# A change to a kernel

A Trainium2 kernel in raw Bass. Each change is traced through the code before it is run; then its result is given, and at the end why.

## The inputs

From the reference program:

~~~python
D_MODEL = 1024
BATCH = 1
SEQ = 256
DEPTH = 1
N_META = 16
CHUNK = 64
N_PAD = CHUNK - N_META
GLA_HEADS = 4
GLA_DK = 128
GLA_DV = 256
GLA_KEY = GLA_HEADS * GLA_DK
GLA_VAL = GLA_HEADS * GLA_DV
GATE_RANK = 16
GATE_TAU = 16.0
SSM_WIDTH = D_MODEL
SSM_GROUP = 16
SSM_GROUPS = SSM_WIDTH // SSM_GROUP
SSM_STATE = 64
D_FF = 4 * D_MODEL
EPS = 1e-6
Q_END = GLA_KEY
K_END = Q_END + GLA_KEY
V_END = K_END + GLA_VAL
R_END = V_END + GLA_VAL
A_END = R_END + GATE_RANK
U_END = A_END + SSM_WIDTH
G1_END = U_END + D_MODEL
IN_WIDTH = G1_END + D_MODEL
MEM_LEN = 256
M_HEADS = 4
M_DV = D_MODEL // 8
M_DQK = M_DV // 2
M_CONV = 4
M_CHUNK = 64
A_HEADS = 8
A_KV_HEADS = 2
A_DH = 64
WINDOW = 128
A_BLOCK = 128
X_HEADS = 4
X_DH = D_MODEL // X_HEADS
P_HEADS = 8
P_NKEYS = 128
P_EXPERTS = P_NKEYS * P_NKEYS
P_KEY_DIM = 128
P_TOPK = 16
P_TOKEN_BLOCK = 128
P_IN = sum(IN_SIZES)
MIX_WIDTH = M_HEADS * M_DV + A_HEADS * A_DH
_drawn_inputs = setup_inputs
def setup_inputs(seed=0):
    out = dict(first_inputs(seed))
    for name, value in second_inputs(seed + 1).items():
        if name != "x":
            out[name + "_2"] = value
    return out
def setup_inputs(seed=0):
    import zlib
    import numpy as np
    out = dict(_drawn_inputs(seed))
    spreads = {}
    factors = {'a_re': 8.0,
     'b_re': 3.515,
     'b_im': 3.522,
     'c_re': 3.534,
     'c_im': 3.562,
     'b_glu': 4.306,
     'g_mix_2': 7.583,
     'conv_b_2': 8.0,
     'b_igate_2': 200.0,
     'g_mhead_2': 8.0,
     'sinks_2': 8.0,
     'g_cross_2': 8.0,
     'g_mem_2': 8.0,
     'g_ffn_2': 8.0,
     'w_pq_2': 6.686,
     'sub_keys1_2': 6.816,
     'sub_keys2_2': 6.85,
     'expert_down_2': 7.399,
     'expert_up_2': 6.68,
     'g_final_2': 23.064}
    for name, (base, spread) in spreads.items():
        noise = np.random.default_rng([zlib.crc32(name.encode()), seed]).standard_normal(out[name].shape)
        drawn = base * np.exp(spread * noise) if base else spread * noise
        out[name] = __import__('jax').numpy.asarray(drawn.astype(out[name].dtype))
    for name, factor in factors.items():
        out[name] = (out[name] * factor).astype(out[name].dtype)
    return out
~~~

## The kernel

This version passes the check below. Parts that the changes do not touch are left out, as marked.

~~~python
from contextlib import ExitStack
import numpy as np
import concourse.bass as bass
from concourse import mybir
F32 = mybir.dt.float32
I32 = mybir.dt.int32
U32 = mybir.dt.uint32
ALU = mybir.AluOpType
ACT = mybir.ActivationFunctionType
AX = mybir.AxisListType
P = 128
D = 1024
KT = D // P
# ... lines 14 to 16 left out
T2 = SEQ
CW = 256
RING = 4
# ... lines 20 to 28 left out
BEFORE = [EARLY + EVEN * ((p + 1) // 2) + ODD * (p // 2) for p in range(17)]
KEYS = BEFORE[16] + 44
MH, MQK, MV = 4, 64, 128
AH, AKV, ADH = 8, 2, 64
XH, XD = 4, 256
PH, PK, PTOP, PEXP = 8, 128, 16, 128 * 128
STEPS = [([0, 1, 2, 3], [1, 3]), ([4, 5, 6, 7], [5, 6, 7]), ([8, 9, 10, 11], [9, 11]), ([12, 13, 14, 15], [13, 15])]
STEPS0 = [(rows, []) for rows, _ in STEPS]
STEPS1 = STEPS[:2] + [([8, 9], [9]), ([10, 11], [11]), ([12], [12]), ([13], [13]), ([14], [14]), ([15], [])]
# ... lines 38 to 44 stand in the diff
MAXNEG = -3.0e38
COLS = {}
_n = 0
for _name, _w in [("g_mix_pre", 8), ("g_mix_post", 8), ("g_ffn_pre", 8), ("g_ffn_post", 8), ("b_gate", 4),
                  ("gla_norm_g", 8), ("d_skip", 8), ("b_glu", 16), ("g_mix_2", 8), ("conv_w_2", 16),
                  ("conv_b_2", 4), ("g_mhead_2", 4), ("g_cross_2", 8), ("g_mem_2", 8), ("g_ffn_2", 8),
                  ("b_igate_2", 1), ("b_fgate_2", 1), ("sinks_2", 8), ("g_final_2", 8)]:
    COLS[_name] = (_n, _w)
    _n += _w
NCOLS = _n
STREAM = [("u", 4), ("qk", 4), ("v", 4), ("r", 4), ("zg", 4), ("zs", 4), ("w_glu", 8), ("w_o_gla", 4),
          ("w_out", 4), ("xk0", 2), ("w_ff1", 16), ("w_ff2", 16), ("xk1", 2), ("mqk_mo", 4),
          ("aq", 2), ("mv", 2), ("xva", 3), ("w_out_2", 4), ("xvb", 1), ("xq", 4), ("pq", 5)]
FIRST = {}
_n = 0
for _name, _w in STREAM:
    FIRST[_name] = _n
    _n += _w
NCHUNK = _n
def layout(x):
# ... lines 65 to 77 left out
    g = {"u": u, "qk": np.concatenate([q, k], 1), "r": r, "zg": zg, "zs": zs, "v": v, "w_glu": x["w_glu"][0],
# ... lines 79 to 81 left out
         "aq": aqp, "mv": mv, "w_out_2": wo2, "xq": x["w_xq_2"][0],
         "pq": np.concatenate([x["w_pq_2"][0][:, CW:5 * CW], x["w_pq_2"][0][:, 7 * CW:]], 1)}
    fm = lambda m: m.reshape(-1, KT, P).transpose(2, 1, 0)
    table = np.zeros((P, NCOLS), np.float32)
    for name, (at, n) in COLS.items():
# ... lines 87 to 89 left out
        elif name in ("b_igate_2", "b_fgate_2"):
            table[0:P:32, at] = v0
        elif name == "sinks_2":
# ... lines 93 to 108 left out
    out = {
# ... lines 110 to 120 left out
        "pq5": chunks(x["w_pq_2"][0][:, 5 * CW:6 * CW])[0],
# ... lines 122 to 125 left out
def build(nc, a):
    ctx = ExitStack()
    def sb(name, shape, dt=F32):
        return ctx.enter_context(nc.sbuf_tensor(name, shape, dt))
    def sem(name):
        return ctx.enter_context(nc.semaphore(name))
    ring = sb("ring", [P, RING, KT, CW])
    feat = sb("feat", [P, 10, 8, T1])
    H, XN, SQ, UU, YS, QK, RR, ZG, ZS, EX = (feat[:, i] for i in range(10))
    FFH = feat[:, 3:7].rearrange("p s k t -> p (s k) t")[:, :, 0:T2]
# ... lines 136 to 145 left out
    epsc = sb("epsc", [P, 1])
# ... lines 147 to 181 left out
    psD = ctx.enter_context(nc.psum_tensor("psD", [P, 4, 512], F32))
    psB = ctx.enter_context(nc.psum_tensor("psB", [P, 2, 512], F32))
    psY = ctx.enter_context(nc.psum_tensor("psY", [P, 512], F32))
    psN = ctx.enter_context(nc.psum_tensor("psN", [P, 512], F32))
    s_w = [sem(f"s_w{j}") for j in range(RING)]
    s_chunk = sem("s_chunk")
# ... lines 188 to 226 left out
    def root_act(i):
# ... lines 228 to 230 left out
        (nc.scalar.activation(RT[:, 0, 0:T2], psN[:, 0:T2], ACT.Sqrt, bias=epsc[:, 0:1], scale=1.0 / D)
# ... lines 232 to 234 left out
    def memory_squares_act():
        nc.scalar.wait_ge(s_mem, 16)
# ... lines 237 to 268 left out
    def norm0_act():
# ... lines 270 to 275 left out
        nc.scalar.activation(RT[:, 0, 0:T1], psN[:, 0:T1], ACT.Sqrt, bias=epsc[:, 0:1], scale=1.0 / D).then_inc(s_rt, 1)
# ... lines 277 to 312 left out
    def add_dve(name):
        for j in range(4):
            c, v = FIRST[name] + j, slice(2 * j, 2 * j + 2)
            nc.vector.wait_ge(s_chunk, c + 1)
            (nc.vector.tensor_tensor(H2[:, v], H2[:, v], psD[:, 2 * (c % 2):2 * (c % 2) + 2, 0:T2], ALU.add)
             .then_inc(s_dev, 1))
    def dense_pe(first, n, x, T, hook=None):
        def body(it):
            for j in range(RING):
                slot, b = (first + j) % RING, 2 * ((first + j) % 2)
                nc.tensor.wait_ge(s_w[slot], ((first + j) // RING + it + 1) * 16)
                if first + j >= 2:
                    nc.tensor.wait_ge(s_dev, first + j - 1 + RING * it)
                for m in range(2):
                    for k in range(KT):
                        mm = nc.tensor.matmul(psD[:, b + m, 0:T], ring[:, slot, k, m * P:(m + 1) * P],
                                              x[:, k], start=(k == 0), stop=(k == KT - 1))
                mm.then_inc(s_chunk, 1)
# ... lines 331 to 333 left out
    def one_act(first, j, T, out):
        nc.scalar.wait_ge(s_chunk, first + j + 1)
        out(0, j, psD[:, 2 * (j % 2):2 * (j % 2) + 2, 0:T]).then_inc(s_dev, 1)
    def dense_act(first, n, T, out):
        def body(it):
            for j in range(RING):
                b = 2 * ((first + j) % 2)
                nc.scalar.wait_ge(s_chunk, first + j + 1 + RING * it)
                out(it, j, psD[:, b:b + 2, 0:T]).then_inc(s_dev, 1)
# ... lines 343 to 352 left out
    def s5_param_dve(link):
# ... lines 354 to 417 left out
        for half in range(2):
# ... lines 419 to 421 left out
            f = psB[:, :, :].rearrange("p b (q c n) -> p (b q) c n", q=2, c=2)
# ... lines 423 to 440 left out
    def s5_expand_pe(half):
# ... lines 442 to 445 left out
        for i in range(4):
            mm = nc.tensor.matmul(psB[:, i // 2, (i % 2) * 256:(i % 2) * 256 + 256],
# ... lines 448 to 475 left out
        nc.scalar.activation(half(COS, g), PROD, ACT.Identity, scale=-2.0, bias=1.0).then_inc(s_tab, 1)
        nc.scalar.wait_ge(s_tab, g + 1)
    BUB = [psD[:, 2:4, 0:T1], psB[:, :, 0:T1]]
# ... lines 479 to 492 left out
    YB = [psY, psN]
# ... lines 494 to 564 left out
    def gate_low_pe():
        nc.tensor.wait_ge(s_small, 32)
        for k in range(KT):
            r = 32 * (k % 4)
            mm = nc.tensor.matmul(psY[r:r + 32, 0:T1], walow[:, k, :], XN[:, k], start=(k < 4), stop=(k >= 4),
                                  tile_position=(0, r), skip_group_check=True)
        mm.then_inc(s_al, 1)
    def gate_up_pe(h):
        if h >= 2:
            nc.tensor.wait_ge(s_gzc, h - 1)
        (nc.tensor.matmul((psY, psN)[h % 2][:, 0:T1], wgu[:, h * P:(h + 1) * P], alow[:, :], start=True, stop=True)
         .then_inc(s_gz, 1))
    def gate_low_act():
        nc.scalar.wait_ge(s_al, 1)
        nc.scalar.activation(alow[:, :], psY[:, 0:T1], ACT.Identity).then_inc(s_alc, 1)
    def gate_up_act(h):
        nc.scalar.wait_ge(s_gz, h + 1)
        (nc.scalar.activation(LZ[:, h], (psY, psN)[h % 2][:, 0:T1], ACT.Identity, bias=col("b_gate", h))
# ... lines 583 to 626 left out
    KTB = [psB[:, 0], psB[:, 1], psY]
    SCB = [psN, psB[:, 0], psB[:, 1]]
# ... lines 629 to 647 left out
    def gla_state_pe(c):
# ... lines 649 to 655 left out
        for h in range(GH):
            mm = nc.tensor.matmul(psB[:, h // 2, (h % 2) * GDV:(h % 2) * GDV + GDV],
# ... lines 658 to 660 left out
    def gla_dve_a(link):
# ... lines 662 to 672 left out
        for c in range(4):
            nc.vector.wait_ge(s_u, c + 1)
            if c == 0:
                ins = nc.vector.tensor_copy(GS[:, 0].rearrange("p (b h) v -> p b (h v)", b=2), psB[:, :, :])
            else:
                nc.vector.wait_ge(s_st, c)
                for h in range(GH):
                    ins = nc.vector.scalar_tensor_tensor(
                        out=GS[:, c, h], in0=GS[:, c - 1, h], scalar=GE[:, h, ends[c]:ends[c] + 1],
                        in1=psB[:, h // 2, (h % 2) * GDV:(h % 2) * GDV + GDV], op0=ALU.mult, op1=ALU.add)
            ins.then_inc(s_st, 1)
    def gla_out_pe(g):
# ... lines 685 to 688 left out
        for h in range(GH):
            for m in range(2):
                i = 2 * h + m
                o = psB[:, i // 4, (i % 4) * P:(i % 4) * P + n]
# ... lines 693 to 701 left out
    def gla_out_act(g):
        t0, n = TOK1[g]
        nc.scalar.wait_ge(s_o, g)
        src = psB[:, :, :].rearrange("p b (i t) -> p (b i) t", t=P)[:, :, 0:n]
# ... lines 706 to 708 left out
    def gla_root_act():
        for h in range(GH):
            nc.scalar.wait_ge(s_hms, h + 1)
            (nc.scalar.activation(GA[:, h, 0:T2], (psB[:, 0], psB[:, 1], psY, psN)[h][:, 0:T2], ACT.Sqrt,
                                  bias=epsc[:, 0:1], scale=1.0 / GDV).then_inc(s_hrt, 1))
    def gla_pe_norm():
        nc.tensor.wait_ge(s_sqa, 2)
        for h in range(GH):
            (nc.tensor.matmul((psB[:, 0], psB[:, 1], psY, psN)[h][:, 0:T2], ones[:, :], SQ[:, 2 * h, 0:T2], start=True,
# ... lines 718 to 739 left out
    def fill(n):
        for i in range(filled[0], filled[0] + n):
# ... lines 742 to 753 left out
            slot = c % RING
            if e == 0:
                nc.tensor.wait_ge(s_w[slot], (c // RING + 1) * 16)
# ... lines 757 to 759 left out
            if name == "v":
# ... lines 761 to 764 left out
                if g:
                    mm = nc.tensor.matmul(psD[:, 0, (g == 2) * CW:(g == 2) * CW + CW], XN[:, k, t0:t0 + w],
                                          ring[:, slot, k, :], start=(k == 0), stop=(k == KT - 1), skip_group_check=True)
                else:
                    r = 32 * (k % 4)
                    mm = nc.tensor.matmul(psD[r:r + 32, 1, 0:CW], XN[:, k, 0:32], ring[:, slot, k, :], start=(k < 4),
                                          stop=(k >= 4), tile_position=(0, r), skip_group_check=True)
            else:
# ... lines 773 to 776 left out
                mm = nc.tensor.matmul(psD[:, m, 0:x.shape[2]], ring[:, slot, k, m * P:(m + 1) * P], x[:, k],
# ... lines 778 to 780 left out
            if e == CALLS[at_] - 1:
                mm.then_inc(s_chunk, 1)
# ... lines 783 to 791 left out
    def drain(upto):
        for i in range(drained[0], upto):
# ... lines 794 to 799 left out
            else:
                nc.scalar.wait_ge(s_chunk, c + 1)
            if name == "v" and m == 0:
                dst, src = VT[:, 1:3, j * CW:(j + 1) * CW], psD[:, 0, :].rearrange("p (g n) -> p g n", g=2)
            elif name == "v":
                dst, src = VT[:, 0, j * CW:(j + 1) * CW], psD[:, 1, 0:CW]
            else:
                d = {"u": UU, "qk": QK, "r": RRB, "zg": ZGB, "zs": ZSB}[name]
                dst, src = d[:, 2 * j + m], psD[:, m, 0:d.shape[2]]
# ... lines 809 to 812 left out
    def chunk_pe(first, j, x, T, fresh=None, ready=None, clear=None, mid=None, place=KT):
        c = first + j
        home, signal, value = HOME.get(c, (ring[:, c % RING], s_w[c % RING], (c // RING + 1) * 16))
        nc.tensor.wait_ge(signal, value)
        if c >= 2:
            nc.tensor.wait_ge(s_dev, clear or c - 1)
        for m in range(2):
            for k in range(KT):
                if ready and m == 0:
                    ready(k)
                if fresh and m == 0:
                    nc.tensor.wait_ge(s_xn, KT * (fresh - 1) + k + 1)
                if mid and m * KT + k == place:
                    mid()
                mm = nc.tensor.matmul(psD[:, 2 * (c % 2) + m, 0:T], home[:, k, m * P:(m + 1) * P],
                                      x[:, k], start=(k == 0), stop=(k == KT - 1))
        mm.then_inc(s_chunk, 1)
    def evac(dst, func, base=0, T=T1):
        return lambda it, j, ps: nc.scalar.activation(dst[:, bass.ds(2 * j + 8 * it, 2), 0:T] if not isinstance(it, int)
# ... lines 832 to 834 left out
    def glu_half(i, only=None):
# ... lines 836 to 839 left out
        for k in range(KT) if only is None else (only,):
            mm = nc.tensor.matmul(psD[:, 2 * (c % 2) + m, 0:T2], ring[:, c % RING, k, m * P:(m + 1) * P], YSB[:, k],
                                  start=(k == 0), stop=(k == KT - 1))
        if m and k == KT - 1:
            mm.then_inc(s_chunk, 1)
    def glu_act(j):
        c = FIRST["w_glu"] + j
        nc.scalar.wait_ge(s_chunk, c + 1)
        for m in range(2):
            i = 2 * j + m
            dst = (UUB, EXB)[i // 8][:, i % 8]
            ins = nc.scalar.activation(dst, psD[:, 2 * (c % 2) + m, 0:T2], (ACT.Identity, ACT.Sigmoid)[i // 8],
                                       bias=col("b_glu", i))
        ins.then_inc(s_dev, 1)
    def ff2_pe(x, T):
        first = FIRST["w_ff2"]
        for mg in range(4):
            for kg in range(RING):
# ... lines 858 to 863 left out
                for m in range(2):
                    for k in range(KT):
                        mm = nc.tensor.matmul(psD[:, 2 * (mg % 2) + m, 0:T], ring[:, c % RING, k, m * P:(m + 1) * P],
                                              x[:, KT * kg + k], start=(kg == 0 and k == 0),
                                              stop=(kg == RING - 1 and k == KT - 1), skip_group_check=True)
                mm.then_inc(s_chunk, 1)
    def ff2_act(dst, T):
        for mg in range(4):
            nc.scalar.wait_ge(s_chunk, FIRST["w_ff2"] + 4 * mg + 4)
            ps = psD[:, 2 * (mg % 2):2 * (mg % 2) + 2, 0:T]
# ... lines 874 to 876 left out
    XN2 = XN[:, :, 0:T2]
# ... lines 878 to 890 left out
    PQ0, PQ5, PQ6 = (whole(v) for v in (SQ.rearrange("p k t -> p (k t)"), H.rearrange("p k t -> p (k t)"), small))
# ... lines 892 to 901 left out
    SELG = carve([2, MH, 32])
# ... lines 903 to 913 left out
    QH = feat[:, 3:5].rearrange("p s k t -> p (s k) t")[:, :, 0:T2]
    SCO = feat[:, 5:7].rearrange("p s k t -> p (s k t)")[:, 0:4096].rearrange("p (t x n) -> p t x n", t=2, x=16)
    XTOK, ACC = (feat[:, i].rearrange("p k t -> p (k t)")[:, 0:2 * D].rearrange("p (t d) -> p t d", t=2)
# ... lines 917 to 934 left out
    GM = carve([1])
    DIAG = carve([NT, P])
    ACB = VT[:, 2]
    QH0, SCO0, SCOH = carve([2, P]), carve([2, PK]), carve([2, PK])
    AD, COEF = QH0[:, 0, 0:PTOP], SCO0[:, 0, 0:PTOP]
    GFIN = [psD[:, i] for i in range(2)]
    FS = carve([2, 4])
    F7 = carve([2, 4])
# ... lines 943 to 949 stand in the diff
    XPT = soon[4].rearrange("p (n b t) -> p n b t", n=4, b=4)
    assert at[0] <= ARENA and FIRST["pq"] % RING == 0
    assert len(GPAIR) == PTOP
    (s_mem, s_kv, s_c2, s_if, s_ifl, s_conv, s_silu, s_mrow, s_acol, s_acs, s_rb, s_dt, s_de, s_ms2, s_pt,
     s_num, s_hm, s_hsq, s_hs, s_hr, s_cat, s_akv, s_aks, s_ws, s_wsb, s_wmx, s_wex, s_wpn, s_wt, s_wtc, s_wo_,
     s_woc) = (sem(n) for n in (
         "s_mem", "s_kv", "s_c2", "s_if", "s_ifl", "s_conv", "s_silu", "s_mrow", "s_acol", "s_acs", "s_rb",
         "s_dt", "s_de", "s_ms2", "s_pt", "s_num", "s_hm", "s_hsq", "s_hs", "s_hr", "s_cat", "s_akv", "s_aks",
         "s_ws", "s_wsb", "s_wmx", "s_wex", "s_wpn", "s_wt", "s_wtc", "s_wo_", "s_woc"))
    s_ha, s_vh, s_vev = sem("s_ha"), sem("s_vh"), sem("s_vev")
    def tok_pe(first, j, x, mid=None):
# ... lines 961 to 963 left out
        for g in range(2):
            for k in range(KT):
                mm = nc.tensor.matmul(psD[:, 2 * (c % 2) + g, 0:CW], x[:, k, g * P:(g + 1) * P], ring[:, c % RING, k, :],
                                      start=(k == 0), stop=(k == KT - 1))
            if g == 0 and mid:
                mid()
        mm.then_inc(s_chunk, 1)
    def tok_act(first, j, dst):
        c = first + j
        nc.scalar.wait_ge(s_chunk, c + 1)
        (nc.scalar.activation(dst, psD[:, 2 * (c % 2):2 * (c % 2) + 2, 0:CW], ACT.Identity).then_inc(s_dev, 1))
    def pair_act(first, j, dst, func=ACT.Identity):
        c = first + j
        nc.scalar.wait_ge(s_chunk, c + 1)
        (nc.scalar.activation(dst, psD[:, 2 * (c % 2):2 * (c % 2) + 2, 0:T2], func).then_inc(s_dev, 1))
    def small2_pe():
        nc.tensor.wait_ge(s_kv, 32)
        for k in range(KT):
            r = 32 * (k % 4)
            mm = nc.tensor.matmul(psY[r:r + 32, 0:T2], wif[:, k, :], XN2[:, k], start=(k < 4), stop=(k >= 4),
                                  tile_position=(0, r), skip_group_check=True)
        mm.then_inc(s_if, 1)
        for k in range(KT):
            mm = nc.tensor.matmul(psB[:, 0, 0:T2], WKV[:, k, 0:P], XN2[:, k], start=(k == 0), stop=(k == KT - 1))
        nc.tensor.wait_ge(s_c2, 1)
        nc.tensor.wait_ge(s_aks, 1)
        for i in range(2):
            mm = nc.tensor.matmul(psY[:, i * T2:(i + 1) * T2], SELG[:, i].rearrange("p h x -> p (h x)"), GPART, start=True, stop=True)
        mm.then_inc(s_if, 1)
        for g in range(2):
            for k in range(KT):
                mm = nc.tensor.matmul(psB[:, 1, g * P:(g + 1) * P], XN2[:, k, g * P:(g + 1) * P], WKV[:, k, P:2 * P],
                                      start=(k == 0), stop=(k == KT - 1))
        mm.then_inc(s_akv, 1)
    def small2_act(link):
        nc.scalar.wait_ge(s_if, 1)
        nc.scalar.activation(GPART, psY[:, 0:T2], ACT.Identity).then_inc(s_aks, 1)
        nc.scalar.wait_ge(s_if, 2)
        r = ROWS
        nc.scalar.activation(r[:, 3], psY[:, 0:T2], ACT.Identity, bias=col("b_igate_2", 0))
        link(nc.scalar.activation(r[:, 4], psY[:, T2:2 * T2], ACT.Identity, bias=col("b_fgate_2", 0)))
# ... lines 1005 to 1008 left out
        nc.scalar.activation(AK, psB[:, 0, 0:T2], ACT.Identity)
        nc.scalar.activation(AV[:, :, :], psB[:, 1, 0:2 * P].rearrange("p (g n) -> p g n", g=2),
# ... lines 1011 to 1024 left out
    def mrows_dve(link):
# ... lines 1026 to 1035 left out
        (nc.vector.tensor_copy(ACOL.rearrange("p s h -> p (s h)"),
                               psY[:, 0:2 * P].rearrange("p (n x) -> p n x", x=32)[:, :, 0]).then_inc(s_acs, 1))
    RB = [psB[:, 0], psB[:, 1], psY[:, :], psN[:, :]]
    def mturn_pe():
        nc.tensor.wait_ge(s_mrow, 1)
        nc.tensor.wait_ge(s_ifl, 1)
        for s in range(2):
            mm = nc.tensor.transpose(psY[:, s * P:(s + 1) * P], ROWS[:, 0, s * P:(s + 1) * P], ident[:, :])
# ... lines 1044 to 1107 left out
    def mroot_act():
        nc.scalar.wait_ge(s_ha, 2)
        nc.scalar.activation(RH[:, :, :], RH[:, :, :], ACT.Sqrt, scale=1.0 / MV).then_inc(s_hr, 1)
# ... lines 1111 to 1131 left out
    WB = [psD[:, i] for i in range(4)]
    VFILL = [("mv", 0), ("mv", 1), ("xva", 0), ("xva", 1), ("xva", 2)]
    vfilled = [0]
    def vbank(h):
        return psD[:, 2 + h % 2, 0:CW]
    def vfill_pe(n):
        for i in range(vfilled[0], vfilled[0] + n):
# ... lines 1139 to 1147 left out
            x = XN2 if name == "mv" else MEM
            mm = nc.tensor.matmul(vbank(h), x[:, k, g * P:(g + 1) * P], ring[:, c % RING, k, :], start=(k == 0),
                                  stop=(k == KT - 1), skip_group_check=True)
            if k == KT - 1:
                mm.then_inc(s_chunk if g else s_vh, 1)
        vfilled[0] += n
    def vdrain_act(h):
        name, j = VFILL[h // 2]
        c, g = FIRST[name] + j, h % 2
        if g:
            nc.scalar.wait_ge(s_chunk, c + 1)
# ... lines 1159 to 1162 left out
    WS = [psD[:, i] for i in range(2)]
# ... lines 1164 to 1287 left out
        mprod_dve()
        wsoft1_dve(link)
        mout_dve(link)
        wsoft2_dve(link)
        mnorm_sum_dve()
        mnorm_dve(link)
    s_xs, s_xmx, s_xex, s_xpn, s_xt, s_xtc, s_xo, s_xoc = (sem(n) for n in (
        "s_xs", "s_xmx", "s_xex", "s_xpn", "s_xt", "s_xtc", "s_xo", "s_xoc"))
    XBANK = {(0, 0): psB[:, 0], (0, 1): psB[:, 1], (1, 0): psY[:, :], (1, 1): psN[:, :]}
# ... lines 1297 to 1304 stand in the diff
        return slice(t * P, (t + 1) * P)
    def cross_scores_pe(h):
        nc.tensor.wait_ge(s_dev, FIRST["xq"] + h + 1)
        for t in range(2):
            for m in range(2):
                mm = nc.tensor.matmul(XBANK[t, h // 2][:, (h % 2) * T2:(h % 2) * T2 + T2], QX[:, 2 * h + m, blk(t)],
                                      KX[:, 2 * h + m], start=(m == 0), stop=(m == 1))
            if h % 2:
                mm.then_inc(s_xs, 1)
    def cross_turn_pe(t, p):
        n = 2 * p + t
        nc.tensor.wait_ge(s_xpn, n + 1)
        nc.tensor.wait_ge(s_dev, FIRST["xq"] + 4)
# ... lines 1318 to 1321 left out
        mm.then_inc(s_xt, 1)
    def cross_out_pe(t, p):
# ... lines 1324 to 1330 left out
        mm.then_inc(s_xo, 1)
    def residual_pe(t):
        if t:
            nc.tensor.wait_ge(s_psc, 2)
            nc.tensor.wait_ge(s_xtc, 4)
        else:
            nc.tensor.wait_ge(s_dev, FIRST["xq"] + 3)
# ... lines 1338 to 1340 left out
        if t:
            mm.then_inc(s_xs, 1)
# ... lines 1343 to 1353 left out
    def hturn_pe(t, b):
# ... lines 1355 to 1357 left out
        if t and b:
            nc.tensor.wait_ge(s_psc, 1)
        for i in range(4):
            at_ = 512 * b + i * P
            mm = nc.tensor.transpose(HTURN[t, b][:, i * P:(i + 1) * P], ACC[:, t, at_:at_ + P], ident[:, :])
        mm.then_inc(s_ht, 1)
    def query0_pe(t, m, mid=None):
        if t:
            nc.tensor.wait_ge(s_ttc, m + 1)
# ... lines 1367 to 1374 stand in the diff
    def score0_pe(t, x):
        nc.tensor.wait_ge(s_qe, 2 * t + x + 1)
        (nc.tensor.matmul(SBANK[t, x][:, 0:PK], QH[:, x, blk(t)] if t else QH0[:, x], SKT[:, x], start=True, stop=True)
         .then_inc(s_ps, 1))
    def xturn_pe(t):
        if t:
            nc.tensor.wait_ge(s_xoc, 4)
        for half in range(2):
            for k in range(4):
                mm = nc.tensor.transpose((XBANK[t, half])[:, k * P:(k + 1) * P], XN2[:, 4 * half + k, blk(t)],
                                         ident[:, :])
            mm.then_inc(s_tt, 1)
    def blocks_pe():
        for j in range(4):
            chunk_pe(FIRST["xq"], j, XN2, T2, fresh=5 if j == 0 else None)
# ... lines 1390 to 1406 left out
        query0_pe(0, 0)
        query0_pe(0, 1, mid=lambda: score0_pe(0, 0))
        score0_pe(0, 1)
        xturn_pe(0)
        cross_out_pe(1, 0)
        cross_out_pe(1, 1)
        residual_pe(1)
        project_pe(1, (0, 1), range(8))
# ... lines 1415 to 1425 stand in the diff
        nc.vector.wait_ge(s_xs, n + 1)
        link(nc.vector.tensor_reduce(XMX[:, n], XBANK[t, p].rearrange("p (h s) -> p h s", h=2), AX.X, ALU.max))
        nc.vector.tensor_scalar(XNM[:, n], XMX[:, n], -XSCALE, None, ALU.mult).then_inc(s_xmx, 1)
    def cross_share_dve(t, p, link):
        n = 2 * p + t
        nc.vector.wait_ge(s_xex, n + 1)
        link(nc.vector.reciprocal(XRC[:, n], XSM[:, n]))
        for h in range(2):
            ins = nc.vector.tensor_scalar(XP[:, n, h], XP[:, n, h], XRC[:, n, h:h + 1], None, ALU.mult)
        ins.then_inc(s_xpn, 1)
    def cross_turned_dve(t, p):
        n = 2 * p + t
        nc.vector.wait_ge(s_xt, n + 1)
        nc.vector.tensor_copy(XPT[:, n].rearrange("p b t -> p (b t)"), XTURN[t, p]).then_inc(s_xtc, 1)
    def gains_dve(b):
        nc.vector.wait_ge(s_ht, b + 1)
        g = col("g_ffn_2", 4 * b, 4).unsqueeze(2).to_broadcast([P, 4, P])
        (nc.vector.tensor_tensor(XN2[:, 4 * b:4 * b + 4, 0:P], HTURN[0, b].rearrange("p (k t) -> p k t", k=4), g, ALU.mult)
         .then_inc(s_xh, 1))
    def rstd_dve(t):
        nc.vector.wait_ge(s_frt, t + 1)
        nc.vector.reciprocal(F7[:, t, 2:3], F7[:, t, 1:2]).then_inc(s_rs, 1)
# ... lines 1448 to 1470 left out
    def cross_out_act(t, p):
        nc.scalar.wait_ge(s_xo, 2 * t + p + 1)
# ... lines 1473 to 1479 left out
    def state_root_act(t):
        nc.scalar.wait_ge(s_acc, 2 * t + 2)
        nc.scalar.activation(XTOK[:, t], ACC[:, t], ACT.Square, accum_out=F7[:, t, 0:1]).then_inc(s_fsq, 1)
        nc.scalar.wait_ge(s_fsq, t + 1)
        (nc.scalar.activation(F7[:, t, 1:2], F7[:, t, 0:1], ACT.Sqrt, bias=epsc[:, 0:1], scale=1.0 / D)
         .then_inc(s_frt, 1))
    def query0_act(t, m):
        nc.scalar.wait_ge(s_qh, 2 * t + m + 1)
# ... lines 1488 to 1494 stand in the diff
        (nc.scalar.activation(dst, SBANK[t, x][:, 0:PK], ACT.Identity, scale=F7[:, t, 2:3])
         .then_inc(s_psc, 1))
    def xturn_act(t):
        for half in range(2):
            nc.scalar.wait_ge(s_tt, 2 * t + half + 1)
            if half == 0:
                nc.scalar.wait_ge(s_rs, t + 1)
            (nc.scalar.activation(XTOK[:, t, 512 * half:512 * half + 512], XBANK[t, half], ACT.Identity,
                                  scale=F7[:, t, 2:3]).then_inc(s_ttc, 1))
    def blocks_act(first_gate, first_gelu):
        for j in range(3):
            pair_act(FIRST["xq"], j, QX[:, 2 * j:2 * j + 2])
        for t in range(2):
            cross_exp_act(t, 0)
        pair_act(FIRST["xq"], 3, QX[:, 6:8])
        for t in range(2):
            cross_exp_act(t, 1)
        nc.scalar.activation(F7[:, 1, 3:4], epsc[:, 0:1], ACT.Sqrt)
        cross_out_act(0, 0)
        cross_out_act(0, 1)
        state_act(0, 0)
        state_act(0, 1)
        for m in range(2):
            query0_act(0, m)
            score0_act(0, m)
        xturn_act(0)
        cross_out_act(1, 0)
# ... lines 1522 to 1527 stand in the diff
            for i in range(4):
                k = 4 * b + i
                ins = nc.scalar.activation(XN2[:, k, P:T2], HTURN[1, b][:, i * P:(i + 1) * P], ACT.Identity,
# ... lines 1531 to 1542 stand in the diff
            "s_uset", "s_diag", "s_fin", "s_fsq", "s_frt"))
    s_gb = [sem(f"s_gb{j}") for j in range(PTOP)]
    s_qh, s_qe = sem("s_qh"), sem("s_qe")
    def steps(g):
        return STEPS0 if g == 0 else STEPS1 if g == 2 * PH - 1 else STEPS
    NDOT, NUP, NTURN, NCOEF = {}, {}, {}, {}
    vrows = trows = 0
    for _g in range(2 * PH):
        for _q, (_rows, _turned) in enumerate(steps(_g)):
# ... lines 1552 to 1562 left out
    def pair(g, i):
        return SOON[i % len(SOON)] if g == 0 else i
    def filled_pair(g, i):
        if g == 0:
            return i // len(SOON) + 1
        return g + sum(pair(0, j) == i for j in range(PTOP))
    def used(g, i):
        return (s_usev, NUP[g, i]) if (g, i) in NUP else (s_uset, NTURN[g, i])
    def peer_pe():
# ... lines 1572 to 1578 stand in the diff
                    mm = nc.tensor.matmul(psB[:, h % 2, (2 * t + x) * PK:(2 * t + x + 1) * PK],
# ... lines 1580 to 1589 stand in the diff
                    nc.tensor.wait_ge(s_usev, NUP[fixed, 10])
                    for half in range(2):
                        nc.tensor.matmul(sums[t][half][:, 0:512], ident[:, :], ACC[:, t, 512 * half:512 * half + 512],
                                         start=False, stop=True, skip_group_check=True)
                for i in turned:
                    nc.tensor.wait_ge(s_diag, NTURN[fixed, i] if g is None else NTURN[1, i] + NT * (g - 1))
                    for half in range(2):
                        row = GPAIR[pair(fixed, i)][:, D + 512 * half:D + 512 * half + 512]
                        mm = nc.tensor.matmul(sums[t][half][:, 0:512], DIAG[:, SLOT[i]], row, start=first, stop=True,
# ... lines 1599 to 1603 left out
        scores(PH - 1)
# ... lines 1605 to 1608 left out
        mm.then_inc(s_xs, 1)
        nc.tensor.wait_ge(s_ttc, 4)
        weigh(0, None, 1, first=True)
        with nc.tensor.Fori(2, PH, 1) as g:
            weigh(0, g)
        nc.tensor.wait_ge(s_psc, PH + 4)
        weigh(1, None, PH, first=True)
        with nc.tensor.Fori(PH + 1, 2 * PH - 1, 1) as g:
            weigh(1, g)
# ... lines 1618 to 1624 stand in the diff
                                           ACT.Identity, scale=F7[:, t, 2:3])
            ins.then_inc(s_psc, 2 if h == PH - 1 else 1)
        for k in range(KT):
# ... lines 1628 to 1646 stand in the diff
            for q in range(len(steps(g))):
                coefficients(g, q)
                if g == PH and q == 0:
                    root(0)
        nc.scalar.activation(FS[:, 1, 3:4], epsc[:, 0:1], ACT.Sqrt)
        root(1)
    lastturn = {}
    def gate(g):
        nc.scalar.wait_ge(s_eid, g + 2)
# ... lines 1656 to 1662 stand in the diff
        nc.scalar.wait_ge(s_usev, NDOT[g, rows[-1]])
        v = AD[:, rows[0]:rows[-1] + 1]
        nc.scalar.activation(v, v, ACT.Gelu).then_inc(s_gel, 1)
    def coefficients(g, q):
        t, h = g // PH, g % PH
        turned = steps(g)[q][1]
        if q == 0 and g > 1:
            gate(g)
        if (g, q) != (1, 0):
            gelu(g, q)
        if turned:
            nc.scalar.wait_ge(s_coef, NCOEF[g, q])
        for i in turned:
            k = SLOT[i]
            if k in lastturn:
                nc.scalar.wait_ge(s_uset, lastturn[k])
            lastturn[k] = NTURN[g, i]
            nc.scalar.activation(DIAG[:, k], ident[:, :], ACT.Identity, scale=COEF[:, i:i + 1]).then_inc(s_diag, 1)
    def root(t):
# ... lines 1682 to 1690 left out
        (nc.scalar.activation(FS[:, t, 1:2], FS[:, t, 0:1], ACT.Sqrt, bias=FS[:, 0, 3:4] if t else epsc[:, 0:1],
# ... lines 1692 to 1726 left out
    def route_first_dve(link):
# ... lines 1728 to 1730 left out
        for x in range(2):
            v.wait_ge(s_psc, x + 1)
# ... lines 1733 to 1748 left out
                VAL[:, 1].unsqueeze(1).to_broadcast([P, PTOP, PTOP]), ALU.add))
        link(v.match_replace(flat_, TV[:, 0, 0:8], flat_, MAXNEG))
        next8(TV, POS, flat_.unsqueeze(1), 1, link)
        tt(GT, TV[:, 0], TV[:, 0, 0:1].to_broadcast([P, PTOP]), ALU.subtract)
        chosen_dve(8, 16, 4, link)
    def route_dve(g, part, link, t=0):
        tt = nc.vector.tensor_tensor
        src = SCOH
        sums = CS.rearrange("p a b -> p (a b)").unsqueeze(1)
# ... lines 1758 to 1764 stand in the diff
            next8(VAL, IDX, src, 2, link)
        if part == 1:
            nc.vector.tensor_copy(IDF[:, :, :], IDX)
            link(tt(CS, VAL[:, 0].unsqueeze(2).to_broadcast([P, PTOP, PTOP]),
                    VAL[:, 1].unsqueeze(1).to_broadcast([P, PTOP, PTOP]), ALU.add))
            top8(tv, POS, sums, 1, link)
        if part == 2:
            next8(tv, POS, sums, 1, link)
            nc.vector.tensor_scalar(PA[:, 0], POS[:, 0], 4, None, ALU.logical_shift_right)
            link(nc.vector.tensor_scalar(PA[:, 1], POS[:, 0], 15, None, ALU.bitwise_and))
            link(nc.vector.tensor_copy(PAF[:, :, :], PA))
        if part == 3:
            oh = OH.rearrange("p c k j -> p (c k) j")
            wide = [P, 2 * PTOP, PTOP]
            tt(GT, tv[:, 0], tv[:, 0, 0:1].to_broadcast([P, PTOP]), ALU.subtract)
            link(tt(oh, PAF.rearrange("p c k -> p (c k)").unsqueeze(2).to_broadcast(wide),
                    IOTA.unsqueeze(1).to_broadcast(wide), ALU.is_equal))
            link(tt(OH, OH, IDF.unsqueeze(2).to_broadcast([P, 2, PTOP, PTOP]), ALU.mult))
# ... lines 1783 to 1790 stand in the diff
            nc.gpsimd.wait_ge(s_eid, g + 2 if g else 1)
            for i in range(PTOP):
                b = pair(g, i)
                if g == 0 and i == 8:
# ... lines 1795 to 1806 stand in the diff
                    nc.gpsimd.wait_ge(s_gb[pair(0, i - 4)], 16)
                last[b] = g, i
                c = g * PTOP + i
                (nc.gpsimd.indirect_dma_start(GPAIR[b], None, a["expert"],
                                              bass.IndirectOffsetOnAxis(ap=EID[:, c:c + 1], axis=0))
                 .then_inc(s_gb[b], 16))
    def down_dve(g, q, like):
        for i in steps(like)[q][0]:
            b = pair(like, i)
# ... lines 1816 to 1854 left out
    def peer_dve(link, looped):
# ... lines 1856 to 1859 left out
        def close():
            dve.wait_ge(s_uset, max(n for (g, _), n in NTURN.items() if g < PH))
            for half, ps in enumerate((psY[:, :], psN[:, :])):
# ... lines 1863 to 1865 left out
        def last_row():
            g, i = 2 * PH - 1, PTOP - 1
            dve.wait_ge(s_uset, max(NTURN.values()))
            for half, ps in enumerate((psB[:, 0], psB[:, 1])):
# ... lines 1870 to 1876 left out
        def scale(t):
            dve.wait_ge(s_frt, t + 3)
            link(dve.reciprocal(FS[:, t, 2:3], FS[:, t, 1:2]))
            dve.wait_ge(s_xs, 6)
# ... lines 1881 to 1889 left out
                    route_dve(g + (h - like), part, link, like // PH)
                coef_dve(g, q, like, link)
                up_dve(like, q)
        for g in range(2 * PH):
            if g % PH == 1:
                looped(g, 2 * PH - 2 if g > PH else PH - 1, lambda at_: passed(at_, g))
            if 1 <= g < PH - 1 or PH + 1 <= g < 2 * PH - 2:
                continue
            for q in range(len(steps(g))):
# ... lines 1899 to 1905 stand in the diff
                coef_dve(g, q, g, link)
                if g == 2 * PH - 1 and q == len(STEPS1) - 1:
                    last_row()
                else:
                    up_dve(g, q)
                if g == 0 and q == 1:
                    for part in range(4):
                        route_dve(1, part, link)
                if g == PH and q == 0:
# ... lines 1915 to 1930 left out
    def _(sp):
# ... lines 1932 to 1934 left out
        def load(j, c):
            sp.dma_start(ring[:, j].rearrange("p k n -> p (k n)"),
                         w[bass.ds(c, 1)].rearrange("a p n -> p (a n)") if not isinstance(c, int) else w[c]
# ... lines 1938 to 1951 left out
        with sp.Fori(1, NCHUNK // RING, 1) as it:
            for j in range(RING):
                sp.wait_ge(s_chunk, RING * it + (j + 1 - RING))
                load(j, RING * it + j)
        sp.wait_ge(s_chunk, FIRST["pq"] + 3)
# ... lines 1957 to 1959 left out
    def _(pool):
# ... lines 1961 to 1967 left out
        g.memset(epsc[:, :], EPS)
# ... lines 1969 to 2000 left out
        pool.dma_start(MEM, a["memT"]).then_inc(s_mem, 16)
# ... lines 2002 to 2011 left out
        gate = SELG.rearrange("p i h x -> p (i h) x")[:, :, 0]
        every = lambda j: ident[:, j:j + 1].to_broadcast([P, P])
        g.tensor_tensor(gate, ident[:, 0:2 * MH], ident[:, 32:32 + 2 * MH], ALU.add)
        link(g.tensor_tensor(SELB, every(0), every(32), ALU.add))
        g.tensor_tensor(gate, gate, ident[:, 64:64 + 2 * MH], ALU.add)
        link(g.tensor_tensor(SELB, SELB, every(64), ALU.add))
        g.tensor_tensor(gate, gate, ident[:, 96:96 + 2 * MH], ALU.add)
        g.tensor_tensor(SELB, SELB, every(96), ALU.add).then_inc(s_c2, 1)
        pool.wait_ge(s_ms, 7)
        for j in range(4):
            pool.dma_start(XOW[j].rearrange("p k n -> p (k n)"), a["xo"][j]).then_inc(s_xw, 16)
        pool.dma_start(PQ0.rearrange("p k n -> p (k n)"), a["pq0"]).then_inc(s_sk, 16)
        pool.dma_start(SKT[:, 0], a["sub1"]).then_inc(s_sk, 16)
        pool.dma_start(SKT[:, 1], a["sub2"]).then_inc(s_sk, 16)
        pool.dma_start(PQ6.rearrange("p k n -> p (k n)"), a["pq6"]).then_inc(s_sk, 16)
# ... lines 2027 to 2034 stand in the diff
        act.dma_start(AR[0:ST], a["a_re"]).then_inc(s_s5, 16)
        act.dma_start(AI[0:ST], a["a_im"]).then_inc(s_s5, 16)
        act.dma_start(LST[0:ST], a["log_step"]).then_inc(s_s5, 16)
        n = [0]
        def link(ins):
            n[0] += 1
            ins.then_inc(s_a, 1)
            act.wait_ge(s_a, n[0])
# ... lines 2043 to 2093 left out
        for j in range(RING):
            c, v = FIRST["w_out"] + j, slice(2 * j, 2 * j + 2)
            ps = psD[:, 2 * (c % 2):2 * (c % 2) + 2, 0:T2]
            act.wait_ge(s_chunk, c + 1)
# ... lines 2098 to 2139 left out
        blocks_act(first_gate, lambda: coefficients(0, 0))
        peer_act(link)
    @block.vector
    def _(dve):
# ... lines 2144 to 2178 left out
        prenorm_dve(3, H2, "g_ffn_pre", XN2, link)
# ... lines 2180 to 2188 left out
        prenorm_dve(5, H2, "g_mix_2", XN2, link)
# ... lines 2190 to 2195 left out
        prenorm_dve(6, H2, "g_cross_2", XN2, link)
# ... lines 2197 to 2199 left out
    def _(pe):
# ... lines 2201 to 2204 left out
        chunk_pe(FIRST["u"], 0, XN, T1, fresh=1)
        chunk_pe(FIRST["u"], 1, XN, T1)
# ... lines 2207 to 2243 left out
        chunk_pe(FIRST["w_out"], 0, RRB, T2, ready=lambda k: pe.wait_ge(s_mix, k // 2 + 1))
        memory_sums_pe()
        for j in range(1, RING):
            chunk_pe(FIRST["w_out"], j, RRB, T2)
        chunk_pe(FIRST["xk0"], 0, MEM, T2, fresh=2, mid=lambda: sums_pe(2), place=5)
        chunk_pe(FIRST["xk0"], 1, MEM, T2, mid=lambda: sums_pe(3))
        for j in range(4):
            chunk_pe(FIRST["w_ff1"], j, XN2, T2, fresh=None if j else 3)
        dense_pe(FIRST["w_ff1"] + RING, 3, XN2, T2)
        ff2_pe(FFH, T2)
        chunk_pe(FIRST["xk1"], 0, MEM, T2, clear=FIRST["w_ff2"] + 12, mid=lambda: sums_pe(4), place=5)
        chunk_pe(FIRST["xk1"], 1, MEM, T2, mid=lambda: sums_pe(5))
        for j in range(4):
            chunk_pe(FIRST["mqk_mo"], j, XN2, T2, fresh=4 if j == 0 else None)
        small2_pe()
        for j in range(2):
            chunk_pe(FIRST["aq"], j, XN2, T2)
# ... lines 2261 to 2266 left out
        for j in range(4):
            chunk_pe(FIRST["w_out_2"], j, CAT, T2, ready=None if j else mixed, clear=None if j else FIRST["w_out_2"])
        tok_pe(FIRST["xvb"], 0, MEM, mid=lambda: sums_pe(6))
# ... lines 2270 to 2285 left out
~~~

## The check

Each version is built for the chip and then run in the instruction-level simulator with its race detector on. The run must end, and the outputs must be finite and agree with the reference within bounds. A version can fail by a data race, a semaphore race, a deadlock, NaN or inf, wrong values, a read of memory that it has not written, or a refusal by the build. The simulator fills memory that was never written with NaN and refuses most reads of bytes that still belong to an earlier tile.

## Change 1, to the kernel above

~~~diff
--- before.py
+++ after.py
@@ -38,7 +38,7 @@
 SLOT = {i: k for k, i in enumerate(i for _, turned in STEPS for i in turned)}
 NT = len(SLOT)
 SLOT.update({12: SLOT[5], 14: SLOT[6]})
-SOON = [4, 5, 6, 9, 10, 11, 12, 0, 3]
+SOON = [4, 5, 6, 7, 9, 10, 11, 12]
 MQK_SCALE = MQK ** -0.5
 MAGIC = 1.5 * 2.0 ** 23
 NEG = -1.0e30
@@ -943,7 +943,7 @@
     XMX, XNM, XSM, XRC = (carve([4, 2]) for _ in range(4))
     slot = lambda v: v.rearrange("p k t -> p (k t)")[:, 0:2 * D]
     soon = [carve([2 * D]) for _ in range(6)] + [VT[:, 0:2].rearrange("p a d -> p (a d)"), slot(ZS), slot(SQ)]
-    late = {1: slot(feat[:, 3]), 2: slot(ring[:, 3]), 7: slot(ring[:, 0]), 8: slot(ring[:, 1]), 13: slot(ring[:, 2]),
+    late = {0: slot(ring[:, 0]), 1: soon[8], 2: slot(ring[:, 1]), 3: slot(feat[:, 3]), 8: slot(ring[:, 3]), 13: slot(ring[:, 2]),
             14: slot(XN), 15: slot(feat[:, 4])}
     GPAIR = [soon[SOON.index(i)] if i in SOON else late[i] for i in range(PTOP)]
     XP = soon[3].rearrange("p (n h s) -> p n h s", n=4, h=2)
@@ -1297,8 +1297,8 @@
     XTURN = {(0, 0): psD[:, 2], (1, 0): psD[:, 3], (0, 1): psD[:, 2], (1, 1): psD[:, 3]}
     XSUM = {(0, 0): psD[:, 0], (0, 1): psD[:, 1], (1, 0): psD[:, 2], (1, 1): psD[:, 3]}
     HTURN = {(0, 0): psD[:, 2], (0, 1): psB[:, 0], (1, 0): psD[:, 0], (1, 1): psD[:, 1]}
-    QBANK = {(0, 0): psB[:, 1], (0, 1): psD[:, 0], (1, 0): psB[:, 0], (1, 1): psB[:, 1]}
-    SBANK = {(0, 0): psD[:, 1], (0, 1): psD[:, 2], (1, 0): psD[:, 2], (1, 1): psD[:, 3]}
+    QBANK = {(0, 0): psB[:, 1], (0, 1): psD[:, 0], (1, 0): psB[:, 0, 0:P], (1, 1): psB[:, 0, P:2 * P]}
+    SBANK = {(0, 0): psD[:, 1], (0, 1): psD[:, 2], (1, 0): psB[:, 0, 2 * P:3 * P], (1, 1): psB[:, 0, 3 * P:4 * P]}
     s_xw = sem("s_xw")
     s_acc, s_ht, s_xh, s_rs, s_h3 = (sem(n) for n in ("s_acc", "s_ht", "s_xh", "s_rs", "s_h3"))
     def blk(t):
@@ -1367,8 +1367,8 @@
         for k in range(KT):
             if mid and k == 4:
                 mid()
-            if m == 0 and k % 4 == 0:
-                nc.tensor.wait_ge(s_xh, 2 * t + k // 4 + 1)
+            if t == m == 0 and k % 4 == 0:
+                nc.tensor.wait_ge(s_xh, k // 4 + 1)
             mm = nc.tensor.matmul(QBANK[t, m][:, 0:P], PQ0[:, k, m * P:(m + 1) * P], XN2[:, k, blk(t)], start=(k == 0),
                                   stop=(k == KT - 1))
         mm.then_inc(s_qh, 1)
@@ -1415,11 +1415,6 @@
         project_pe(1, (2, 3), range(8))
         hturn_pe(1, 0)
         hturn_pe(1, 1)
-        query0_pe(1, 0)
-        query0_pe(1, 1)
-        xturn_pe(1)
-        score0_pe(1, 0)
-        score0_pe(1, 1)
     XSCALE = float(XD) ** -0.5
     def cross_peak_dve(t, p, link):
         n = 2 * p + t
@@ -1488,7 +1483,7 @@
         dst = QH[:, m, blk(t)] if t else QH0[:, m]
         nc.scalar.activation(dst, QBANK[t, m][:, 0:P], ACT.Identity).then_inc(s_qe, 1)
     def score0_act(t, x):
-        nc.scalar.wait_ge(s_ps, 2 * t + x + 1)
+        nc.scalar.wait_ge(s_ps, 3 * t + x + 1)
         if x == 0:
             nc.scalar.wait_ge(s_rs, t + 1)
         dst = SCO[:, t, x] if t else SCO0[:, x]
@@ -1522,6 +1517,7 @@
         cross_out_act(1, 1)
         first_gate()
         state_act(1, 0)
+        first_gelu()
         state_act(1, 1)
         for b in range(2):
             nc.scalar.wait_ge(s_ht, 3 + b)
@@ -1531,12 +1527,7 @@
                                            scale=col("g_ffn_2", k))
             ins.then_inc(s_xh, 1)
         state_root_act(1)
-        first_gelu()
-        for m in range(2):
-            query0_act(1, m)
-        xturn_act(1)
-        for x in range(2):
-            score0_act(1, x)
+        nc.scalar.activation(F7[:, 1, 3:4], epsc[:, 0:1], ACT.Gelu)
     (s_sk, s_ps, s_psc, s_tt, s_ttc, s_eid, s_io, s_gel, s_coef, s_usev, s_uset, s_diag, s_fin, s_fsq, s_frt) = (
         sem(n) for n in (
             "s_sk", "s_ps", "s_psc", "s_tt", "s_ttc", "s_eid",  "s_io", "s_gel", "s_coef", "s_usev",
@@ -1572,7 +1563,9 @@
         sums = ((psY, psN), (psB[:, 0], psB[:, 1]))
         HOME.update({FIRST["pq"] + 4: (PQ5, s_mem, 32), FIRST["pq"] + 5: (PQ6, s_sk, 64)})
         def scores(h):
-            nc.tensor.wait_ge(s_psc, max(h + 2, 4))
+            nc.tensor.wait_ge(s_psc, max(h + 2, 5) if h > 1 else 2)
+            if h == 1:
+                nc.tensor.wait_ge(s_ttc, 2)
             nc.tensor.wait_ge(s_dev, FIRST["xq"] + 4 + h)
             for t in range(2):
                 for x in range(2):
@@ -1580,10 +1573,19 @@
                                           QH[:, 2 * h + x, t * P:(t + 1) * P], SKT[:, x], start=True, stop=True)
             mm.then_inc(s_ps, 1)
         def queries(h):
-            if h == 2:
-                nc.tensor.wait_ge(s_psc, 4)
-            chunk_pe(FIRST["pq"], h - 1, XN2, T2, clear=FIRST["xq"] + 2 + h,
-                     mid=(lambda: scores(h - 1)) if h > 1 else None, place=3)
+            chunk_pe(FIRST["pq"], h - 1, XN2, T2, clear=FIRST["xq"] + 2 + h, ready=entered if h == 1 else None,
+                     mid=None if h == 1 else later_scores if h == 2 else lambda: scores(h - 1), place=3)
+            if h == 1:
+                xturn_pe(1)
+                scores(1)
+                query0_pe(1, 0)
+                query0_pe(1, 1)
+        def entered(k):
+            if k % 4 == 0:
+                nc.tensor.wait_ge(s_xh, 3 + k // 4)
+        def later_scores():
+            score0_pe(1, 0)
+            score0_pe(1, 1)
         def weigh(t, g, fixed=1, first=False):
             for q, (_, turned) in enumerate(steps(fixed)):
                 if fixed == 2 * PH - 1 and q == 4:
@@ -1618,7 +1620,9 @@
         weigh(1, None, 2 * PH - 1)
     def peer_act(link):
         def scored(h):
-            nc.scalar.wait_ge(s_ps, h + 4)
+            nc.scalar.wait_ge(s_ps, h + 4 if h > 1 else 3)
+            if h == 1:
+                nc.scalar.wait_ge(s_rs, 2)
             for t in range(2):
                 ins = nc.scalar.activation(SCO[:, t, 2 * h:2 * h + 2],
                                            psB[:, h % 2, t * T2:(t + 1) * T2].rearrange("p (x n) -> p x n", x=2),
@@ -1628,19 +1632,23 @@
             ins = nc.scalar.activation(DIAG[:, k], ident[:, :], ACT.Identity, scale=col("g_final_2", k))
         ins.then_inc(s_io, 1)
         for h in range(1, PH):
+            if h > 2:
+                scored(h - 1)
+            if h in (3, 4):
+                coefficients(0, h - 1)
+            if h == 5:
+                gate(1)
             if h == 6:
-                coefficients(0, 3)
-            if h > 1:
-                scored(h - 1)
-            if h == 4:
-                coefficients(0, 2)
-            if h == 6:
-                gate(1)
-            if h == 7:
                 gelu(1, 0)
             pair_act(FIRST["pq"], h - 1, QH[:, 2 * h:2 * h + 2])
             if h == 1:
                 coefficients(0, 1)
+                scored(1)
+                xturn_act(1)
+                query0_act(1, 0)
+                query0_act(1, 1)
+                score0_act(1, 0)
+                score0_act(1, 1)
         scored(PH - 1)
         nc.scalar.wait_ge(s_xs, 6)
         for g in range(1, 2 * PH):
@@ -1656,7 +1664,6 @@
         nc.scalar.activation(GT, GT, ACT.Exp, accum_out=GM)
     def first_gate():
         gate(0)
-        nc.scalar.activation(F7[:, 1, 3:4], epsc[:, 0:1], ACT.Sqrt)
     def gelu(g, q):
         t, h = g // PH, g % PH
         rows = steps(g)[q][0]
@@ -1758,7 +1765,7 @@
         tv = TV
         if part == 0:
             if t == 0:
-                nc.vector.wait_ge(s_psc, g + 4)
+                nc.vector.wait_ge(s_psc, 3 if isinstance(g, int) and g == 1 else g + 4)
             link(nc.vector.tensor_scalar(SCOH, SCO.rearrange("p t x n -> p (t x) n")[:, bass.ds(2 * g, 2)], 1.0,
                                          None, ALU.mult))
             top8(VAL, IDX, src, 2, link)
@@ -1783,8 +1790,8 @@
             link(nc.vector.tensor_reduce(SELK.rearrange("p c k -> p (c k)"), oh, AX.X, ALU.add))
             (nc.vector.scalar_tensor_tensor(out=EID[:, bass.ds(g * PTOP, PTOP)], in0=SELK[:, 0], scalar=float(PK),
                                             in1=SELK[:, 1], op0=ALU.mult, op1=ALU.add).then_inc(s_eid, 1))
-    LATEWAIT = {1: (s_ps, 7), 2: (s_chunk, FIRST["pq"] + 4), 7: (s_chunk, FIRST["pq"] + 1),
-                8: (s_chunk, FIRST["pq"] + 2), 13: (s_chunk, FIRST["pq"] + 7), 14: (s_ps, PH + 3), 15: (s_ps, PH + 3)}
+    LATEWAIT = {0: (s_chunk, FIRST["pq"] + 1), 1: (s_qh, 4), 2: (s_chunk, FIRST["pq"] + 2), 3: (s_ps, 7),
+                8: (s_chunk, FIRST["pq"] + 4), 13: (s_chunk, FIRST["pq"] + 7), 14: (s_ps, PH + 3), 15: (s_ps, PH + 3)}
     def gathers_pool():
         last = {}
         for g in range(2 * PH):
@@ -1795,12 +1802,15 @@
                     nc.gpsimd.wait_ge(s_eid, 2)
                 if b in last:
                     nc.gpsimd.wait_ge(*used(*last[b]))
-                elif b == 3:
-                    nc.gpsimd.wait_ge(s_qh, 4)
+                elif g == 0 and i == 3:
+                    nc.gpsimd.wait_ge(s_xt, 4)
+                elif g == 0 and i == 4:
+                    nc.gpsimd.wait_ge(s_xo, 4)
                 elif g == 0 and i in (6, 7):
+                    if i == 6:
+                        nc.gpsimd.wait_ge(s_xs, 5)
+                        nc.gpsimd.dma_start(PQ5.rearrange("p k n -> p (k n)"), a["pq5"]).then_inc(s_mem, 16)
                     nc.gpsimd.wait_ge(s_h3, 4)
-                elif g == 0 and i == 0:
-                    nc.gpsimd.wait_ge(s_xo, 4)
                 elif b in LATEWAIT:
                     nc.gpsimd.wait_ge(*LATEWAIT[b])
                 if g == 0 and 4 <= i < len(SOON):
@@ -1899,7 +1909,7 @@
                 if g % PH == 0 and q == 0:
                     dve.wait_ge(s_ttc, 2 * (g // PH) + 2)
                 down_dve(g, q, g)
-                if g == q == 0:
+                if g == 0 and q == 1:
                     rstd_dve(1)
                 for h, part in routes(g, q):
                     route_dve(h, part, link, h // PH)
@@ -2027,8 +2037,6 @@
         g.iota(IOI, pattern=[[1, PTOP]], base=0, channel_multiplier=0).then_inc(s_io, 1)
         pool.wait_ge(s_io, 1)
         g.tensor_copy(IOTA, IOI).then_inc(s_io, 1)
-        pool.wait_ge(s_xs, 5)
-        pool.dma_start(PQ5.rearrange("p k n -> p (k n)"), a["pq5"]).then_inc(s_mem, 16)
         gathers_pool()
     @block.scalar
     def _(act):
~~~

### Trace

1. The diff, in order.
- `SOON` goes from nine entries to eight: 4, 5, 6, 7, 9, 10, 11, 12.
- `late` gives 0, 2 and 8 the rings 0, 1 and 3, gives 1 `soon[8]` (SQ), and gives 3 `feat[:, 3]`.
- `QBANK[1, *]` and `SBANK[1, *]` become the four quarters of `psB[:, 0]`.
- `query0_pe` keeps its `s_xh` waits only for t=0.
- `blocks_pe` loses the t=1 query, turn and score tail.
- `score0_act` waits `3 * t + x + 1`.
- `first_gelu` moves between the two `state_act(1, *)`, and the ACT tail leaves `blocks_act`.
- `scores`, `queries`, `entered` and `later_scores` reorder PE.
- `scored` and the head loop reorder ACT.
- A Sqrt preload leaves `first_gate`.
- `route_dve` waits 3 for head 1. `LATEWAIT` and the pool waits change, the PQ5 load moves to i=6, and `rstd_dve(1)` moves to q=1.

2. Gather slots. For g=0, i=0..7 takes pairs 4, 5, 6, 7, 9, 10, 11, 12, that is `soon[0..7]`; i=8..15 repeats them. `filled_pair(0, 8)` is 2, and for g=1 a SOON pair gives 1+2=3 and the others 1. i=8 finds b=4 in `last` and waits on `used(0, 0)`. Counts agree.

3. Is XP still read when row 3 lands? XP is `soon[3]`, and i==3 waits `s_xt` 4. Each of four `cross_turn_pe` calls adds one, so XP is finished. XPT is `soon[4]`; i==4 waits `s_xo` 4, which is all four `cross_out_pe`. Rows 0 to 2 use `soon[0..2]`, where neither XP nor XPT lies. VT and ZS stay at i=6 and 7 with `s_h3` 4.

4. Late slots. STREAM sums to FIRST["pq"]=96. Ring 0 holds chunk 96, released at `s_chunk` 97; ring 1 at 98; ring 3 at 100; ring 2 takes the last chunk after 99 and is used until 103. All four match `LATEWAIT`. Pair 1 sits on SQ, which is PQ0, and `s_qh` 4 counts the last `query0_pe(1, 1)`. Pair 3 sits on `feat[:, 3]`, QH of heads 0 to 3. `s_ps` runs 1, 2 for t=0, 3 for `scores(1)`, 4 and 5 for `score0_pe(1, *)`, 6 for head 2, 7 for head 3, so value 7 covers it. The total is 11 = PH+3.

5. PQ5 on H. The load waits `s_xs` 5: four score signals plus `residual_pe(1)`. Its consumer at h=5 waits `s_mem` 32. Rows 0 to 5 before it need only `s_eid`, `s_xt`, `s_xo` and earlier `s_gb`, none dependent on h=5. No cycle.

6. Entry of chunk 96. It writes psD 0 and 1, where HTURN[1, 0] and HTURN[1, 1] lay. `entered` waits `s_xh` 3 at k=0 and 4 at k=4, both in m=0, so each bank is read out before its write, and XN2 columns P:T2 exist. Chunk 97 takes psD 2 and 3. Those held XSUM[1, *], read by `state_act(1, *)` before `s_xh` 3 and 4, and SBANK[0, 1], covered by `scores(1)` waiting `s_psc` 2. The removed `s_psc` 4 wait is not missed.

7. psB before the new work. `scores(1)` writes psB 1 after `s_ttc` 2, and that wait also covers psB 0 from `xturn_pe(0)`. `xturn_pe(1)` writes psY and psN after `s_xoc` 4. `scores(2)` writes psB 0 after `s_psc` 5, the value reached by `score0_act(1, 1)`. `scores(3)` writes psB 1 after 5, where `scored(1)` gave 3. `scores(5)` waits 7, which is `scored(3)`. Final value: 5 + five + 2 = 12 = PH+4.

8. Does the engine order deadlock? ACT at `first_gelu` waits for DVE down(0, 0), whose rows need `s_xt` 4 at most, and `s_ttc` 2 was given by `xturn_act(0)`. ACT then finishes `state_root_act(1)` (`s_frt` 2), `pair_act(pq, 0)`, and `coefficients(0, 1)` after down(0, 1). DVE issues `rstd_dve(1)` right after down(0, 1), freeing `scored(1)` by `s_rs` 2. `route_dve(1, 0)` waits `s_psc` 3, given by that `scored(1)`. At h=6 `gelu(1, 0)` needs row 3 of g=1, waiting `s_ps` 7, reached inside queries(4). It closes without a cycle.

9. The shared bank. PE issues `query0_pe(1, 0)` and then `query0_pe(1, 1)`; the first writes psB[:, 0, 0:128] and adds `s_qh` 3, the second writes psB[:, 0, 128:256]. ACT's `query0_act(1, 0)` waits `s_qh, 2 * t + m + 1` = 3 and reads columns 0:128 of the same bank on all partitions. What holds PE's second query back? Its only visible wait is `s_ttc` m+1 = 2, already reached. What holds ACT until 4? Nothing: the earlier ACT work ends with `xturn_act(1)`, which depends on PE work before both queries. Bytes are disjoint, but the bank and quadrants are the same. The Trainium skill's page "PSUM — Partial Sum Buffer" says two engines on one bank and quadrant at once raise a collision even at disjoint columns, and that guards must be by bank. Before, these were psB 0 and psB 1.

10. The scores repeat it. `score0_pe(1, 0)` waits `s_qe` 3, given by `query0_act(1, 0)`, and writes columns 256:384 while `query0_act(1, 1)` may read 128:256. Then `score0_pe(1, 1)` waits `s_qe` 4 and writes 384:512, while `score0_act(1, 0)`, released by `s_ps` 4, reads 256:384. PE has no wait on `s_psc` 4 between the two scores, and ACT none on `s_ps` 5. They run back to back in `later_scores`, so an overlap here is likely, not merely possible.

11. Are the `has_written` bits a second fault? Each score is a single start=True matmul, and the two query groups are complete before the next start clears the bank. Data are not cleared. Values would be correct apart from a collision.

12. Does the printed code elsewhere allow such overlap? `small2_pe` waits `s_aks` 1 before reusing psY, and `gate_up_pe` alternates psY and psN. No printed place settles that a same-bank overlap at disjoint bytes is tolerated.

13. Weighing. Slot reuse, counts and deadlock order close. What stays open is the unordered PE write and ACT read within psB bank 0, first at `query0_pe(1, 1)` against `query0_act(1, 0)`, and most probably overlapping at the two scores. The forecast is a PSUM bank conflict; the remaining doubt is whether a byte-disjoint overlap is reported.

Verdict before the run: it fails with a data race (chance of passing: 36 in 100).

### Result

The version failed with a data race.

~~~text
PsumBankConflict: PSUM bank conflict (core 0): Activation READ(psB) and the earlier PE WRITE(psB) both use PSUM bank 4, partitions 0-31, and nothing orders them: the earlier instruction is PE instruction #2266 and engine Activation is only synchronized with PE instructions through #2258.
Prior Instruction I-7329 :  PE Matmult out=[dt.float32@psB_set+128:[[1024, 128], [1, 128]]] in=[dt.float32@feat_set+4208:[[21760, 128], [1, 128]], dt.float32@feat_set+6272:[[21760, 128], [1, 128]]] start_tensor_calc=False stop_tensor_calc=True tile_size=(128, 128) tile_position=(0, 0)  update:S[s_qh]++1
Current Instruction I-2143 : ACT Activation wait:S[s_qh]>=3 out=[dt.float32@feat_set+6656:[[21760, 128], [1, 128]]] in=[dt.float32@psB_set:[[1024, 128], [1, 128]], 0, 1, 0] func=ActivationFunctionType.Identity  update:S[s_qe]++1
~~~

## Trying a fix

Step 9 found this. PE #2266 is the last matmul of `query0_pe(1, 1)`, writing at psB+128; ACT I-2143 is `query0_act(1, 0)`, whose `s_qh` 3 orders PE only through #2258. Step 10's two score overlaps share the slip. All three need whole-bank handovers.

~~~diff
--- before.py
+++ after.py
@@ -1374,5 +1374,5 @@
         mm.then_inc(s_qh, 1)
     def score0_pe(t, x):
-        nc.tensor.wait_ge(s_qe, 2 * t + x + 1)
+        nc.tensor.wait_ge(s_qe, 4 if t else x + 1)
         (nc.tensor.matmul(SBANK[t, x][:, 0:PK], QH[:, x, blk(t)] if t else QH0[:, x], SKT[:, x], start=True, stop=True)
          .then_inc(s_ps, 1))
@@ -1480,9 +1480,9 @@
          .then_inc(s_frt, 1))
     def query0_act(t, m):
-        nc.scalar.wait_ge(s_qh, 2 * t + m + 1)
+        nc.scalar.wait_ge(s_qh, 4 if t else m + 1)
         dst = QH[:, m, blk(t)] if t else QH0[:, m]
         nc.scalar.activation(dst, QBANK[t, m][:, 0:P], ACT.Identity).then_inc(s_qe, 1)
     def score0_act(t, x):
-        nc.scalar.wait_ge(s_ps, 3 * t + x + 1)
+        nc.scalar.wait_ge(s_ps, 5 if t else x + 1)
         if x == 0:
             nc.scalar.wait_ge(s_rs, t + 1)
~~~

Both t=1 queries finish before ACT reads, both reads finish before either score, and both scores finish before ACT reads them. `scores(2)` already waits `s_psc` 5. PE issues each pair without needing ACT in between, so the raised counts form no cycle, and no increment moves. The remaining risk is a second fault in the reordered gathers or banks that this conflict hid, some of it resting on left-out lines. Chance of passing: 82 in 100.

The patched version passed the check.

The run confirms that the whole-bank handovers pass with all four results still packed in `psB[:, 0]`. The patch cures the fault: ACT and PE now take that bank in turns, and slots and increment totals stay. It gives up the overlap of ACT's first query and score evacuation with PE's second result. The three changed waits were not tested separately, and the patched version was not run on a chip.

## Why change 1 failed

The rule that decides it is in the message and in the Trainium skill's page "PSUM — Partial Sum Buffer": accesses of two engines are ordered by bank and quadrant, not by address. Before the change the two queries had `psB[:, 0]` and `psB[:, 1]`, and the two scores `psD[:, 2]` and `psD[:, 3]`, so an early signal released only its own bank.

A chip would be exposed too: the page reports PSUM_COLLISION and wrong reads when the accesses coincide.

The trace in hindsight. The forecast was right, and step 9 decided it. The result settles the doubt left in steps 12 and 13: an overlap with disjoint bytes in one bank is reported. Step 10's score conflicts were not reached by the failing run. By the code they stand in the failing version, and the patched version orders them with `s_qe` 4 and `s_ps` 5.

To carry over. When a change packs PSUM results that had separate banks into columns of one bank on the same quadrants, check that each reader on another engine waits for the last PE write to that bank issued before PE next waits for that reader, not just for the write of its own columns, and that PE's next write there waits for the last of those reads.
